# A change to a kernel

A Trainium2 kernel in raw Bass. Each change is traced through the code before it is run; then its result is given, and at the end why.

## The inputs

From the reference program:

~~~python
D_MODEL = 1024
BATCH = 1
SEQ = 1024
DEPTH = 2
DEC_BATCH = 8
DEC_SEQ = 1
PAST_LEN = 8192
PAGE_SIZE = 128
N_EVEN = (DEPTH + 1) // 2
N_ODD = DEPTH // 2
S5_WIDTH = D_MODEL // 2
S5_GROUP = 16
S5_GROUPS = S5_WIDTH // S5_GROUP
S5_STATE = 64
MLA_HEADS = 16
MLA_NOPE = 64
MLA_ROPE = 32
MLA_V = 64
MLA_Q_LORA = 384
MLA_KV_LORA = 256
MLA_THETA = 10000.0
MLA_SCALE = 1.0 / math.sqrt(MLA_NOPE + MLA_ROPE)
SWA_HEADS = 16
SWA_KV_HEADS = 4
SWA_HD = 64
SWA_GQ = SWA_HEADS // SWA_KV_HEADS
WINDOW = 128
ROT_DIM = SWA_HD // 4
ROPE_THETA = 500000.0
SWA_SCALE = 1.0 / math.sqrt(SWA_HD)
D_FF = 2816
CONV_W = 3
EPS = 1e-6
NEG = -1e30
Q_BLOCK = 128
EVEN_IN = S5_WIDTH + MLA_Q_LORA + MLA_KV_LORA + MLA_ROPE
EVEN_MIX = S5_WIDTH + MLA_HEADS * MLA_V
ODD_IN = (SWA_HEADS + 2 * SWA_KV_HEADS) * SWA_HD
ODD_MIX = SWA_HEADS * SWA_HD
kernel_name = 'hybrid_s5_mla_swa_convffn_step'
~~~

The reference program's inputs, by name, type and shape:

~~~text
x_prompt: float32 [1, 1024, 1024]
x_sample: float32 [8, 1, 1024]
page_table: int32 [8, 64]
state_s5_re: float32 [1, 8, 32, 64]
state_s5_im: float32 [1, 8, 32, 64]
cache_mla_ckv: float32 [1, 640, 128, 256]
cache_mla_krope: float32 [1, 640, 128, 32]
cache_swa_k: float32 [1, 8, 128, 4, 64]
cache_swa_v: float32 [1, 8, 128, 4, 64]
state_ffn_conv: float32 [2, 8, 2, 2816]
norm_mix: float32 [2, 1024]
norm_ffn: float32 [2, 1024]
final_norm: float32 [1024]
e_w_in: float32 [1, 1024, 1184]
e_s5_lam_re: float32 [1, 32, 64]
e_s5_lam_im: float32 [1, 32, 64]
e_s5_log_dt: float32 [1, 32]
e_s5_b_re: float32 [1, 32, 64, 16]
e_s5_b_im: float32 [1, 32, 64, 16]
e_s5_c_re: float32 [1, 32, 16, 64]
e_s5_c_im: float32 [1, 32, 16, 64]
e_s5_d: float32 [1, 512]
e_s5_w_glu: float32 [1, 512, 512]
e_s5_b_glu: float32 [1, 512]
e_q_norm: float32 [1, 384]
e_w_uq: float32 [1, 384, 16, 96]
e_kv_norm: float32 [1, 256]
e_w_uk: float32 [1, 256, 16, 64]
e_w_uv: float32 [1, 256, 16, 64]
e_w_out: float32 [1, 1536, 1024]
o_w_in: float32 [1, 1024, 1536]
o_sinks: float32 [1, 16]
o_w_out: float32 [1, 1024, 1024]
f_w_gate: float32 [2, 1024, 2816]
f_w_up: float32 [2, 1024, 2816]
f_conv_w: float32 [2, 3, 2816]
f_conv_b: float32 [2, 2816]
f_w_down: float32 [2, 2816, 1024]
~~~

## The kernel

This version passes the check below. Parts that the changes do not touch are left out, as marked.

~~~python
from contextlib import ExitStack
import numpy as np
import concourse.bass as bass
from concourse import mybir
F32 = mybir.dt.float32
F32R = mybir.dt.float32r
I32 = mybir.dt.int32
# ... lines 8 to 13 stand in the diff
T = 1024
NS = 8
NT = T + NS
TT = NT // 3
QB = T // P
DFF = 2816
KF = DFF // P
PAST = 8192
PAGE = 128
PAGES = PAST // PAGE
POOL_PAGES = 640
G5, W5, S5 = 32, 16, 64
NTILE5 = G5 * S5 // P
QL, KVL = 384, 256
H = 16
NOPE, ROPE, DV = 64, 32, 64
KVH, HD = 4, 64
EPS = 1e-6
CONST_LOADS = 4
SLAB_AT = 229344 - 2 * 2 * KD * P * 4
NEG = -1e30
MLA_SCALE = 1.0 / float(np.sqrt(NOPE + ROPE))
SWA_SCALE = 1.0 / float(np.sqrt(HD))
MAGIC = 12582912.0
class Chain:
    def __init__(self, eng, sem, start):
        self.eng, self.sem, self.n, self.local = eng, sem, start, 0
    def mark(self, ins):
        self.n = self.n + 1
        self.local += 1
        ins.then_inc(self.sem, 1)
    def settle(self):
        self.eng.wait_ge(self.sem, self.n)
    def link(self, ins):
        self.mark(ins)
        self.settle()
    def enter(self, i, per):
        self.base, self.local = self.n, 0
# ... lines 52 to 55 left out
class Slabs:
    def __init__(self, nc, sb, sem, ones):
        self.nc, self.ones = nc, ones
# ... lines 59 to 71 left out
    def load(self, sp, s, n, kc, src):
        sp.wait_ge(self.split_done[s], n + 1)
        sp.dma_start(self.raw[:, s, 0:kc, :], src).then_inc(self.raw_in[s], 16)
    def split(self, pool, s, n, kc):
# ... lines 76 to 79 left out
        one = self.ones[:, 0:1].unsqueeze(2).broadcast_to((P, kc, P))
        nc.gpsimd.tensor_tensor(hi, raw, one, ALU.mult).then_inc(self.hi_done[s], 1)
# ... lines 82 to 84 left out
    def products(self, pe, s, n, kc, x_hi, x_lo, before=()):
# ... lines 86 to 98 left out
def build(nc, A, O):
    with ExitStack() as outer:
        def scope(ctx):
            def sb(name, shape, dt=F32):
                return ctx.enter_context(nc.sbuf_tensor("sb_" + name, shape, dt))
# ... lines 104 to 106 left out
        def sem(name):
            return outer.enter_context(nc.semaphore(name))
        osb, _ = scope(outer)
        const_in = sem("const_in")
        ones = osb("ones", [P, P])
        slabs = Slabs(nc, osb, sem, ones)
        ident = osb("ident", [P, P])
# ... lines 114 to 126 left out
        V = nc.vector
# ... lines 128 to 132 left out
            def _(sp):
                sp.dma_start(ident[:, :], A["ident"]).then_inc(const_in, 16)
                sp.dma_start(swap16[:, :], A["swap16"]).then_inc(const_in, 16)
                sp.dma_start(gains[:, :], A["gains"]).then_inc(const_in, 16)
                sp.dma_start(gq[:, :], A["gq"]).then_inc(const_in, 16)
                sp.wait_ge(const_in, CONST_LOADS * 16)
            @block.vector
            def _(dve):
                nc.vector.memset(ones[:, :], 1.0)
                nc.vector.memset(eps[:, :], EPS)
                for s in range(2):
                    dve.sem_inc(slabs.split_done[s], 1)
                    dve.sem_inc(slabs.mm_done[s], 1)
                    dve.sem_inc(slabs.free[s], 1)
# ... lines 147 to 173 left out
        def norm_roots(act, i, dst, width):
            for t in range(3):
                act.wait_ge(norm_sum, 3 * i + t + 1)
                nc.scalar.activation(rstd[:, t * TT:(t + 1) * TT], dst(t), ACT.Sqrt,
                                     scale=1.0 / width, bias=eps[:, 0:1]).then_inc(norm_root, 1)
# ... lines 179 to 186 left out
        with ExitStack() as ctx:
# ... lines 188 to 193 left out
            n0 = slabs.take(5)
# ... lines 195 to 206 left out
                def _(pool):
                    with pool.Fori(0, 5) as i:
                        for s in range(2):
                            slabs.split(pool, s, i + n0, KD)
                @block.tensor
                def _(pe):
                    slabs.products(pe, 0, n0, KD, hi, lo, paced(pe, 0))
                    slabs.products(pe, 1, n0, KD, hi, lo, {
                        1: lambda: (norm_sums(pe, 0, acc, tot, 0), norm_sums(pe, 0, acc, tot, 1)),
                        4: lambda: norm_sums(pe, 0, acc, tot, 2)})
                    with pe.Fori(0, 4) as i:
                        for s in range(2):
                            slabs.products(pe, s, i + (n0 + 1), KD, hi, lo)
                @block.scalar
                def _(act):
                    for k in range(KD):
                        act.wait_ge(norm_x_in[k], 16)
                        norm_act(act, 0, k, x[:, k, :], gain(k), acc[:, :], sq[:, :])
                    norm_roots(act, 0, tot, D)
# ... lines 226 to 239 left out
        def root_mean(act, tot, width):
            act.wait_ge(qn_sum, qn_at["chunks"])
            nc.scalar.activation(rstd.rearrange("p (a b) -> p a b", a=3), tot[:, :, 0:TT], ACT.Sqrt,
                                 scale=1.0 / width, bias=eps[:, 0:1]).then_inc(qn_root, 1)
# ... lines 244 to 250 left out
        def norm_phase(name, x, kc, width, gain, plain, save=None):
            with ExitStack() as ctx:
# ... lines 253 to 255 left out
                n0, r0 = qn_at["chunks"], qn_at["roots"]
# ... lines 257 to 263 left out
                        def _(sp):
                            for k in range(kc):
                                sp.wait_ge(qn_y, y0 + k + 1)
                                store(sp, save(k), plain(k))
                    @block.scalar
                    def _(act):
                        for k in range(kc):
                            if k >= 2:
                                act.wait_ge(qn_sum, n0 + k - 1)
                            nc.scalar.activation(sq[:, k % 2, :], x(k), ACT.Square).then_inc(qn_sq, 1)
                        root_mean(act, tot, width)
                    @block.tensor
                    def _(pe):
                        sum_squares(pe, sq, tot, kc, n0)
                    @block.vector
                    def _(dve):
                        ch = Chain(dve, dve_chain, chain_at["dve"])
                        dve.wait_ge(qn_root, r0 + 1)
                        ch.link(nc.vector.reciprocal(rstd[:, :], rstd[:, :]))
                        for k in range(kc):
                            nc.vector.scalar_tensor_tensor(out=plain(k), in0=x(k), scalar=gain(k), in1=rstd[:, :],
                                                           op0=ALU.mult, op1=ALU.mult).then_inc(qn_y, 1)
                        chain_at["dve"] = ch.n
# ... lines 287 to 290 left out
        zsb, _ = scope(mid)
# ... lines 292 to 295 left out
        with ExitStack() as ctx:
# ... lines 297 to 324 left out
            s_done, s_read, h_done = sem("s5_s_done"), sem("s5_s_read"), sem("s5_h_done")
# ... lines 326 to 648 left out
                def _(sp):
                    sp.dma_start(wg[:, :, :, :], A["s5_wglu"].rearrange("m p k c -> p m k c")).then_inc(w_in, 16)
                    sp.dma_start(bg[:, :], A["s5_bglu"]).then_inc(w_in, 16)
# ... lines 652 to 663 left out
                def _(act):
                    act.wait_ge(w_in, 32)
                    for m in range(4):
                        act.wait_ge(mm_done, m + 1)
                        nc.scalar.activation(gate[:, m, :].rearrange("p (a b) -> p a b", a=3), out[:, m % 2, :, 0:TT],
                                             ACT.Sigmoid, bias=bg[:, m:m + 1]).then_inc(gate_done, 1)
                @block.vector
                def _(dve):
                    dve.wait_ge(mm_done, 4)
                    for m in range(4):
                        dve.wait_ge(gate_done, m + 1)
                        nc.vector.tensor_tensor(mix5[:, m, :], mix5[:, m, :], gate[:, m, :], ALU.mult)
# ... lines 676 to 680 left out
        dec_w_in, pages_in = sem("dec_w_in"), sem("dec_pages_in")
# ... lines 682 to 684 left out
        with ExitStack() as ctx:
# ... lines 686 to 688 left out
            rot_in, kr_sw, kr_done = sem("rot_in"), sem("kr_sw_done"), sem("kr_done")
# ... lines 690 to 692 left out
                def _(sp):
                    sp.dma_start(rot[:, :, :], A["rot_mla"]).then_inc(rot_in, 16)
                    store(sp, O["ckv"].rearrange("c p t -> p c t"), z[:, 7:9, :])
                    sp.wait_ge(kr_done, 1)
                    store(sp, O["krope"], z[0:ROPE, 9, :])
                    sp.wait_ge(out_sem, stores[0])
                @block.tensor
                def _(pe):
                    for t in range(3):
                        last = nc.tensor.matmul(sw[0:ROPE, t, 0:TT], swap16[0:ROPE, 0:ROPE],
                                                z[0:ROPE, 9, t * TT:(t + 1) * TT], start=True, stop=True)
                    last.then_inc(kr_sw, 1)
                @block.vector
                def _(dve):
                    ch = Chain(dve, dve_chain, chain_at["dve"])
                    dve.wait_ge(rot_in, 16)
                    nc.vector.tensor_tensor(t1[:, :], z[0:ROPE, 9, :], rot[0:ROPE, 0, :], ALU.mult)
                    dve.wait_ge(kr_sw, 1)
                    ch.link(nc.vector.tensor_tensor(split3(t2[:, :]), sw[0:ROPE, :, 0:TT], split3(rot[0:ROPE, 1, :]), ALU.mult))
                    nc.vector.tensor_tensor(z[0:ROPE, 9, :], t1[:, :], t2[:, :], ALU.add).then_inc(kr_done, 1)
                    chain_at["dve"] = ch.n
        HG, QK = 4, NOPE + ROPE
        with ExitStack() as ctx:
# ... lines 716 to 720 left out
            prob, probT = sb("mla_prob", [P, 2, T]), sb("mla_probT", [P, 2, QB, P])
            mx, nmx, rs, rinv = (sb("mla_" + n, [P, 4]) for n in ("mx", "nmx", "rs", "rinv"))
# ... lines 723 to 726 left out
            s_done, mx_done, exp_done = sem("mla_s"), sem("mla_mx"), sem("mla_exp")
            t_done, ta_ev, td_ev = sem("mla_t"), sem("mla_ta_ev"), sem("mla_td_ev")
            pv_done, o_done = sem("mla_pv"), sem("mla_o")
            UNITS, NPROJ = 32, 10
            units = [(hp, qb, hh) for hp in range(2) for qb in (0, 7, 1, 6, 2, 5, 3, 4) for hh in range(2)]
            batches = []
# ... lines 733 to 737 left out
            NB = len(batches)
# ... lines 739 to 743 left out
            with nc.Block() as block:
# ... lines 745 to 755 left out
                def _(pe):
                    pe.sem_inc(proj, 1)
                    MM = nc.tensor.matmul
                    with pe.Fori(0, 4) as gi:
# ... lines 760 to 799 left out
                        def scores(u):
# ... lines 801 to 804 left out
                            for c0 in range(0, n, 512):
                                c1 = min(n, c0 + 512)
# ... lines 807 to 809 left out
                        def turn(u):
# ... lines 811 to 819 left out
                        def values(u):
# ... lines 821 to 847 left out
                def _(act):
                    act.sem_inc(ta_ev, 1)
                    with act.Fori(0, 4) as gi:
# ... lines 851 to 860 left out
                        for v in (1, 3):
                            act.wait_ge(proj, gi * NPROJ + (8 + v))
                            nc.scalar.copy(vg[:, 2 * v:2 * v + 2, :], v2(bank[:, 7, :])).then_inc(act_ev, 1)
                        def exponential(u):
                            hp, qb, hh = units[u]
                            act.wait_ge(mx_done, gi * UNITS + (u + 1))
                            if u >= 2:
                                act.wait_ge(t_done, gi * NB + (of_unit(u - 2)[-1] + 1))
                            nc.scalar.activation(prob[:, u % 2, 0:(qb + 1) * P],
                                                 bank[:, 2 * (u % 2):2 * (u % 2) + 2, :].rearrange("p a b -> p (a b)")[:, 0:(qb + 1) * P],
                                                 ACT.Exp, scale=MLA_SCALE, bias=nmx[:, u % 4:u % 4 + 1],
                                                 accum_out=rs[:, u % 4:u % 4 + 1]).then_inc(exp_done, 1)
                        def turned(u):
                            for b in of_unit(u):
                                if b % 2 == 0:
                                    _, b0, nb = batches[b]
                                    act.wait_ge(t_done, gi * NB + (b + 1))
                                    if u >= 2:
                                        act.wait_ge(pv_done, gi * UNITS + (u - 1))
                                    nc.scalar.copy(probT[:, u % 2, b0:b0 + nb, :],
                                                   bank[:, 4, 0:nb * P].rearrange("p (a b) -> p a b", b=P)).then_inc(ta_ev, 1)
                        def outputs(pr):
                            (hp, qb, _), b = units[2 * pr], of_pair(pr)
                            if b % 2 == 0:
                                act.wait_ge(t_done, gi * NB + (b + 1))
                                nc.scalar.copy(mixa[:, bass.ds(gi * 2 + hp, 1), qb * P:(qb + 1) * P],
                                               bank[:, 4:5, 0:P]).then_inc(ta_ev, 1)
# ... lines 888 to 896 left out
                def _(dve):
                    ch = Chain(dve, dve_chain, chain_at["dve"])
                    V = nc.vector
                    dve.sem_inc(o_done, 1)
                    dve.sem_inc(td_ev, 1)
                    V.tensor_copy(kg[NOPE:QK, :, :], z[0:ROPE, 9, 0:T].unsqueeze(1).broadcast_to((ROPE, HG, T)))
                    dve.wait_ge(mask_in, 16)
                    n0 = ch.n
                    PER = 1 + 3 * UNITS
                    with dve.Fori(0, 4) as gi:
# ... lines 907 to 928 left out
                        V.tensor_copy(qs[:, bass.ds(gi * HG, HG), :], qg[:, :, T:NT]).then_inc(qs_done, 1)
                        def maximum(u):
# ... lines 931 to 934 left out
                            dve.wait_ge(s_done, gi * UNITS + (u + 1))
                            ch.link(V.tensor_tensor(diag, diag, mask[:, 1, :], ALU.add))
                            ch.link(V.tensor_reduce(mx[:, c], s[:, 0:(qb + 1) * P], AX, ALU.max))
                            V.tensor_scalar(nmx[:, c], mx[:, c], -MLA_SCALE, None, ALU.mult).then_inc(mx_done, 1)
                        def normalise(u):
# ... lines 940 to 943 left out
                            dve.wait_ge(pv_done, gi * UNITS + (u + 1))
                            if pr >= 2:
                                dve.wait_ge(t_done, gi * NB + (of_pair(pr - 2) + 1))
# ... lines 947 to 949 left out
                        def turned(u):
                            for b in of_unit(u):
                                if b % 2 == 1:
                                    _, b0, nb = batches[b]
                                    dve.wait_ge(t_done, gi * NB + (b + 1))
                                    if u >= 2:
                                        dve.wait_ge(pv_done, gi * UNITS + (u - 1))
                                    V.tensor_copy(probT[:, u % 2, b0:b0 + nb, :],
                                                  bank[:, 5, 0:nb * P].rearrange("p (a b) -> p a b", b=P)).then_inc(td_ev, 1)
                        def outputs(pr):
                            (hp, qb, _), b = units[2 * pr], of_pair(pr)
                            if b % 2 == 1:
                                dve.wait_ge(t_done, gi * NB + (b + 1))
                                V.tensor_copy(mixa[:, bass.ds(gi * 2 + hp, 1), qb * P:(qb + 1) * P],
                                              bank[:, 5:6, 0:P]).then_inc(td_ev, 1)
                        maximum(0)
                        for u in range(UNITS + 2):
                            if u + 1 < UNITS:
                                maximum(u + 1)
                            if 1 <= u <= UNITS:
                                normalise(u - 1)
                            if u < UNITS:
                                turned(u)
                            if u >= 3 and u % 2 == 1:
                                outputs((u - 3) // 2)
# ... lines 975 to 1041 stand in the diff
                            m = MM(bank[:, 6, (c * H + h) * NS:(c * H + h + 1) * NS], wukT[:, h, c * P:(c + 1) * P],
                                   qs[0:NOPE, h, :], start=True, stop=True)
                    m.then_inc(pe_i, 1)
                    pe.wait_ge(dve_i, 1)
                    for n in range(NS):
                        for half in range(2):
                            MM(bank[0:H, n // 2, (n % 2) * KVL + half * P:(n % 2) * KVL + (half + 1) * P],
                               cn[:, half, n, :], ident[:, :], start=True, stop=True)
                            MM(bank[0:H, 7, n:n + 1], ql[:, half, n, :], z[:, 7 + half, T + n:T + n + 1],
                               start=half == 0, stop=False)
                        m = MM(bank[0:H, 7, n:n + 1], qr4[0:ROPE, n, :], z[0:ROPE, 9, T + n:T + n + 1],
# ... lines 1053 to 1117 stand in the diff
                    nc.tensor.transpose(bank[:, 5, 0:NS], top.rearrange("p a h -> p (a h)"), ident[0:NS, 0:NS]).then_inc(pe_i, 1)
                    pe.wait_ge(dve_i, 5)
                    MM(bank[:, 4, 0:NS * H], ones[:, :], lsel.rearrange("p n h -> p (n h)"), start=True, stop=True)
                    for n in range(NS):
                        for half in range(2):
                            m = MM(bank[:, 0, (half * NS + n) * H:(half * NS + n + 1) * H],
                                   o_all[:, n, half * P:(half + 1) * P], sel[:, :], start=True, stop=True)
                    m.then_inc(pe_i, 1)
                    pe.wait_ge(dve_i, 6)
                    for h in range(H):
                        for c in range(2):
# ... lines 1129 to 1256 stand in the diff
                    ch.link(V.tensor_copy(top[:, :, :], top8[:, :].unsqueeze(1).broadcast_to((NS, 4, HP))))
                    dve.sem_inc(dve_i, 1)
                    dve.wait_ge(pe_i, 4)
                    V.tensor_tensor(wts[:, :], m_all[:, :], bank[:, 5, 0:NS], ALU.subtract).then_inc(act_i, 1)
                    dve.wait_ge(act_i, 2)
                    ch.link(V.tensor_tensor(l_all[:, :], l_all[:, :], wts[:, :], ALU.mult))
                    V.tensor_tensor(lsel[:, :, :], l_all[:, :].unsqueeze(2).broadcast_to((P, NS, H)),
                                    sel[:, :].unsqueeze(1).broadcast_to((P, NS, H)), ALU.mult)
                    ch.link(V.tensor_tensor(o_all[:, :, :], o_all[:, :, :], wts[:, :].unsqueeze(2).broadcast_to((P, NS, KVL)),
                                            ALU.mult))
                    dve.sem_inc(dve_i, 1)
                    dve.wait_ge(pe_i, 5)
                    nh = lambda ap: ap.rearrange("p (n h) -> p n h", h=H)
                    ch.link(V.reciprocal(rtot[:, :, :], nh(bank[:, 4, 0:NS * H])))
                    for c in range(2):
                        m = V.tensor_tensor(olat[:, c], nh(bank[:, 0, c * NS * H:(c + 1) * NS * H]), rtot[:, :, :], ALU.mult)
                    ch.link(m)
                    dve.sem_inc(dve_i, 1)
                    dve.wait_ge(pe_i, 6)
                    V.tensor_copy(mixa[:, :, T:NT], bank[:, 1, 0:8 * NS].rearrange("p (a n) -> p a n", n=NS))
                    chain_at["dve"] = ch.n
        mid.close()
# ... lines 1279 to 1286 left out
        def ffn_sp(sp, layer, n):
            sp.dma_start(taps[:, :, :], A["f_taps"][layer]).then_inc(ffn_small_in, 16)
            sp.dma_start(past[:, :, :, :], A["f_past"][layer]).then_inc(ffn_small_in, 16)
            c0 = 0
            for gs in GROUPS:
# ... lines 1292 to 1300 left out
                n, c0 = n + gs + KD // 2, c0 + gs
# ... lines 1302 to 1332 left out
        def ffn_act(act, layer, n):
            k0 = layer * KF
            for gs in GROUPS:
                with act.Fori(0, gs) as ci:
# ... lines 1337 to 1342 left out
                    nc.scalar.copy(a_hi[:, bass.ds(ci, 1), :], a[:, :]).then_inc(ffn_ahi_done, 1)
                n, k0 = n + gs + KD // 2, k0 + gs
        def ffn_dve(dve, ch, layer, n, x, last):
            if layer == 0:
                dve.sem_inc(ffn_alo_done, 1)
# ... lines 1348 to 1350 left out
            c0 = 0
            for grp, gs in enumerate(GROUPS):
                base_n, k0 = ch.n, layer * KF + c0
                with dve.Fori(0, gs) as ci:
# ... lines 1355 to 1357 left out
                    old = lambda q: past[:, bass.ds(f, 1), q, :].rearrange("p a b -> p (a b)")
                    dve.wait_ge(slabs.mm_done[0], ci + (n + 2))
                    ch.link(V.tensor_tensor(v3(g[:, 2:]), slabs.out[:, 0, :, 0:TT], v3(rstd), ALU.mult))
                    dve.sem_inc(slabs.free[0], 1)
# ... lines 1362 to 1398 left out
                n, c0 = n + KD // 2, c0 + gs
# ... lines 1400 to 1478 left out
                def _(pool):
                    out_pool(pool, 3, n_out)
                    ffn_pool(pool, n_ffn)
                    with pool.Fori(0, 6) as i:
                        for s in range(2):
                            slabs.split(pool, s, i + n_in, KD)
# ... lines 1485 to 1554 left out
        with ExitStack() as ctx:
# ... lines 1556 to 1559 left out
            kT = slabs.raw
# ... lines 1561 to 1569 left out
            prob, probT = at("swa_prob", 12, [P, 2, 4, 2 * P]), at("swa_probT", 14, [P, 2, 2, 4 * P])
            mx, m4, nm, dsm, rs, es, den, rinv = (sb("swa_" + n, [P, 2, 4]) for n in
# ... lines 1572 to 1574 left out
            s_done, mx_done, prob_done = sem("swa_s_done"), sem("swa_mx_done"), sem("swa_prob_done")
            exp_done = sem("swa_exp_done")
            t_done = sem("swa_t_done")
            ta_ev, td_ev = sem("swa_ta_ev"), sem("swa_td_ev")
# ... lines 1579 to 1581 left out
            UN = len(units)
# ... lines 1583 to 1681 left out
                    def outputs(i, j):
                        s, p, half = units[j]
                        c0 = 4 * p + 2 * half
                        act.wait_ge(pv_done, i * UN + (j + 3))
                        nc.scalar.copy(mix1[:, c0:c0 + 2, bass.ds(i * 2 * P + s * P, P)],
                                       bank[:, 6 + j % 2, 0:2 * P].rearrange("p (a q) -> p a q", a=2)).then_inc(o_ev, 1)
# ... lines 1688 to 1759 left out
            NH = NS * H
# ... lines 1761 to 1768 left out
                def _(sp):
                    sp.dma_start(vc[:, :, :, :], A["swa_v"]).then_inc(in1, 16)
# ... lines 1771 to 1803 left out
                def _(act):
                    act.wait_ge(dv1, 4)
                    for buf in (s_sb, pn, es1):
                        m = nc.scalar.activation(buf[:, :], buf[:, :], ACT.Exp)
                    m.then_inc(ac1, 1)
# ... lines 1809 to 1876 left out
                def _(pool):
                    out_pool(pool, 2, n_out)
                    ffn_pool(pool, n_ffn)
# ... lines 1880 to 1890 left out
                def _(act):
                    out_parts(act, src1[0], 0, n_out)
                    out_parts(act, src1[1], 1, n_out)
                    out_norm_act(act, 3, n_out + 4, gain_of(3))
                    norm_roots(act, 3, tot, D)
                    ffn_act(act, 1, n_ffn)
                    out_norm_act(act, 4, n_end - 4, None)
                    norm_roots(act, 4, end, D)
# ... lines 1899 to 1926 left out
    half = width // 2
# ... lines 1928 to 1936 left out
    A = {"x": x.reshape(KD, P, NT)}
# ... lines 1938 to 1996 left out
def kernel(**inputs):
# ... lines 1998 to 2002 left out
    A = {k: nc.dram_tensor(k, v.shape, _mybir.dt.from_np(v.dtype), kind="ExternalInput").ap() for k, v in arrays.items()}
# ... lines 2004 to 2007 left out
    R = {k: np.asarray(r["out_" + k]) for k in outs}
    y = R["y"].reshape(D, NT).T
    ckv = R["ckv"].reshape(KVL, NT).T
    kr = R["krope"].T
# ... lines 2012 to 2022 left out
~~~

## The check

Each version is built for the chip and then run in the instruction-level simulator with its race detector on. The run must end, and the outputs must be finite and agree with the reference within bounds. A version can fail by a data race, a semaphore race, a deadlock, NaN or inf, wrong values, a read of memory that it has not written, or a refusal by the build. The simulator fills memory that was never written with NaN and refuses most reads of bytes that still belong to an earlier tile.

## Change 1, to the kernel above

~~~diff
--- before.py
+++ after.py
@@ -8,6 +8,7 @@
 ALU = mybir.AluOpType
 ACT = mybir.ActivationFunctionType
 AX = mybir.AxisListType.X
+AXY = mybir.AxisListType.XY
 P = 128
 D = 1024
 KD = D // P
@@ -975,67 +976,54 @@
                         assert ch.local == PER, ch.local
                     chain_at["dve"] = n0 + 4 * PER
         rotary.close()
-        NCH, CP = 8, 8
-        NQ = CP // 4
-        SLOTS = 4
-        CW = KVL + ROPE
-        HP = 32
+        UP, GP, HP = 16, 4, 32
+        NU, CKS, CW = PAGES // UP, 3, KVL + ROPE
+        NJ = CW // 32
+        WU = NS * NU
         with ExitStack() as ctx:
             sb, ps = scope(ctx)
             page_row = sb("dec_page_row", [1, NS * PAGES], I32)
             ql, qr4 = sb("dec_ql", [P, 2, NS, H]), sb("dec_qr4", [P, NS, H])
-            qc, qd = sb("dec_qc", [P, 2, HP]), sb("dec_qd", [P, 4, HP])
+            qall, qc = sb("dec_qall", [P, NS, KVL // 32, H]), sb("dec_qc", [P, 2, NJ, HP])
             cn = sb("dec_cn", [P, 2, NS, H])
-            ck = sb("dec_ck", [P, SLOTS, CP, CW])
-            kr = sb("dec_kr", [P, 2, CP, ROPE])
-            kT = sb("dec_kT", [P, NQ, P])
-            cT = sb("dec_cT", [P, NQ, 2, 4, P])
-            prob, probT = sb("dec_prob", [P, 2, NQ * P]), sb("dec_probT", [P, 2, NQ * P])
-            m_all, l_all, o_all = sb("dec_m", [P, NS]), sb("dec_l", [P, NS]), sb("dec_o", [P, NS, KVL])
+            ck = sb("dec_ck", [P, CKS, UP, CW])
+            ckT = sb("dec_ckT", [P, 2, UP, CW])
+            flat = lambda c0, c1: z[:, c0:c1, :].rearrange("p a t -> p (a t)")
+            prob = flat(0, 2)[:, 0:2 * GP * P].rearrange("p (x a t) -> p x a t", x=2, a=GP)
+            probT = flat(2, 4)[:, 0:2 * GP * P].rearrange("p (x a t) -> p x a t", x=2, a=GP)
+            o_all = flat(4, 6)[:, 0:NS * KVL].rearrange("p (n c) -> p n c", n=NS)
+            m_all, l_all = sb("dec_m", [P, NS]), sb("dec_l", [P, NS])
             cmax, mnew = sb("dec_cmax", [P, 1]), sb("dec_mnew", [P, 1])
             nbias, drop, decay, rs = (sb("dec_" + n, [P, 2]) for n in ("nbias", "drop", "decay", "rs"))
             top8, top, wts = sb("dec_top8", [NS, HP]), sb("dec_top", [NS, 4, HP]), sb("dec_w", [P, NS])
             lsel, rtot, olat = sb("dec_lsel", [P, NS, H]), sb("dec_rtot", [P, NS, H]), sb("dec_olat", [P, 2, NS, H])
             bank = ps("dec_bank", [P, 8, 512])
-            page_in = [sem(f"dec_page_in{q}") for q in range(SLOTS * NQ)]
+            page_in = [sem(f"dec_page_in{q}") for q in range(CKS * 4)]
             pe_i, dve_i, act_i = sem("dec_pe_i"), sem("dec_dve_i"), sem("dec_act_i")
-            kr_done, q_ready, mx_done = sem("dec_kr_done"), sem("dec_q_ready"), sem("dec_mx")
-            ta_ev, td_ev = sem("dec_ta_ev"), sem("dec_td_ev")
-            s_done = sem("dec_s")
-            p_done, pt_done, o_ev = sem("dec_p"), sem("dec_pt"), sem("dec_o_ev")
-            pt_ev = sem("dec_pt_ev")
-            pv_done = sem("dec_pv")
-            t_done = sem("dec_t")
-            batches = []
-            for c in range(NCH):
-                batches.append((c, None, 0))
-                batches += [(c, q, half) for q in range(NQ) for half in range(2)]
-            NB = len(batches)
-            assert NB % 4 == 0
-            index = batches.index
-            V = nc.vector
-            def previous(n, c, before):
-                return (n, c - 1) if c else None if before is None else (before, NCH - 1)
+            q_ready, q_copied, turned, mx_done = sem("dec_q_ready"), sem("dec_q_copied"), sem("dec_turned"), sem("dec_mx")
+            s_done, p_done, pt_done, pt_ev = sem("dec_s"), sem("dec_p"), sem("dec_pt"), sem("dec_pt_ev")
+            pv_done, o_ev = sem("dec_pv"), sem("dec_o_ev")
+            quads = [slice(32 * b, 32 * b + 32) for b in range(4)]
+            def fetch(eng, kind, w, g):
+                if w >= CKS:
+                    eng.wait_ge(pv_done, w - CKS + 1)
+                _, numbers = nc.values_load_multi_w_load_instructions(
+                    page_row[0:1, w * UP + g * GP:w * UP + (g + 1) * GP], engines=[kind], min_val=0, max_val=POOL_PAGES - 1,
+                    skip_runtime_bounds_check_because="page numbers name pages of the pool")
+                for q, page in enumerate(numbers):
+                    eng.dma_start(ck[:, w % CKS, g * GP + q, :], A["cache"][bass.ds(page, 1)].rearrange("a s c -> s (a c)")
+                                  ).then_inc(page_in[(w % CKS) * 4 + g], 16)
             with nc.Block() as block:
                 @block.sync
                 def _(sp):
                     sp.dma_start(page_row[:, :], A["pages"].rearrange("(o n) p -> o (n p)", o=1)).then_inc(pages_in, 16)
                     sp.wait_ge(pages_in, 16)
-                    with sp.Fori(0, NS) as n:
-                        for c in range(NCH):
-                            sp.wait_ge(pv_done, n * NCH + (c + 1))
-                            _, numbers = nc.values_load_multi_w_load_instructions(
-                                page_row[0:1, bass.ds(n * PAGES + c * CP, CP)], engines=[mybir.EngineType.SP],
-                                min_val=0, max_val=POOL_PAGES - 1,
-                                skip_runtime_bounds_check_because="page numbers name pages of the pool")
-                            for pg, page in enumerate(numbers):
-                                sp.dma_start(ck[:, c % SLOTS, pg, :], A["cache"][bass.ds(page, 1)].rearrange("a s c -> s (a c)")
-                                             ).then_inc(page_in[(c % SLOTS) * NQ + pg // 4], 16)
+                    for w in range(WU):
+                        for g in range(3):
+                            fetch(sp, mybir.EngineType.SP, w, g)
                 @block.tensor
                 def _(pe):
                     MM = nc.tensor.matmul
-                    pe.sem_inc(pv_done, 4)
-                    pe.sem_inc(pt_done, 2)
                     pe.wait_ge(dec_w_in, 48)
                     for h in range(H):
                         for c in range(2):
@@ -1053,65 +1041,41 @@
                                start=False, stop=True)
                     m.then_inc(pe_i, 1)
                     pe.wait_ge(dve_i, 2)
-                    def turn(n, c, q):
-                        if q is None:
-                            pe.wait_ge(kr_done, n * NCH + (c + 1))
-                        for half in range(1 if q is None else 2):
-                            b = index((c, q, half))
-                            pe.wait_ge([ta_ev, td_ev][b % 2], n * (NB // 2) + (b // 2 + 1))
-                            for k in range(NQ if q is None else 4):
-                                src = (kr[:, c % 2, 4 * k:4 * k + 4, :].rearrange("p a b -> p (a b)") if q is None else
-                                       ck[:, c % SLOTS, 4 * q + k, half * P:(half + 1) * P])
-                                m = nc.tensor.transpose(bank[:, b % 4, k * P:(k + 1) * P], src, ident[:, :])
-                            m.then_inc(t_done, 1)
-                    def scores(n, c, q):
-                        if q == 0:
-                            b = index((c, None, 0))
-                            pe.wait_ge([ta_ev, td_ev][b % 2], n * (NB // 2) + (b // 2 + 3))
-                            pe.wait_ge(p_done, n * NCH + (c + 1))
-                            if c == 0:
-                                pe.wait_ge(q_ready, n + 1)
-                        for half in range(2):
-                            b = index((c, q, half))
-                            pe.wait_ge([ta_ev, td_ev][b % 2], n * (NB // 2) + (b // 2 + 3))
-                        s = bank[:, 4 + c % 2, q * P:(q + 1) * P]
-                        MM(s, qd[:, :, :].rearrange("p a h -> p (a h)"), kT[:, q, :], start=True, stop=False)
-                        for k in range(4):
-                            for half in range(2):
-                                m = MM(s[HP * k:HP * (k + 1), :], qc[:, half, :], cT[:, q, half, k, :],
-                                       start=False, stop=half == 1)
+                    def scores(w):
+                        if w % NU == 0:
+                            pe.wait_ge(q_ready, w // NU + 1)
+                        pe.wait_ge(turned, w + 1)
+                        if w:
+                            pe.wait_ge(p_done, w)
+                        x = w % 2
+                        for j in range(NJ):
+                            for g in range(4):
+                                for b in range(4):
+                                    m = MM(bank[quads[g], b, 0:P], qc[quads[b], (w // NU) % 2, j, :],
+                                           ckT[quads[b], x, g * GP:(g + 1) * GP, 32 * j:32 * j + 32],
+                                           start=j == 0, stop=j == NJ - 1)
                         m.then_inc(s_done, 1)
-                    def turn_probs(n, c):
-                        pe.wait_ge(p_done, n * NCH + (c + 3))
-                        pe.wait_ge(pt_ev, n * NCH + (c + 1))
-                        for q in range(NQ):
-                            m = nc.tensor.transpose(bank[:, 7, q * P:(q + 1) * P], prob[:, c % 2, q * P:(q + 1) * P], ident[:, :])
+                    def weighted(w):
+                        x = w % 2
+                        pe.wait_ge(p_done, w + 1)
+                        if w >= 2:
+                            pe.wait_ge(pt_ev, w - 1)
+                        for q in range(GP):
+                            m = nc.tensor.transpose(bank[:, 4 + x, q * P:(q + 1) * P], prob[:, x, q, :], ident[:, :])
                         m.then_inc(pt_done, 1)
-                    def values(n, c):
-                        pe.wait_ge(pt_ev, n * NCH + (c + 2))
-                        pe.wait_ge(o_ev, n * NCH + (c + 2))
-                        for q in range(NQ):
-                            for k in range(4):
-                                m = MM(bank[HP * k:HP * (k + 1), 6, 0:KVL], probT[:, c % 2, q * P + HP * k:q * P + HP * (k + 1)],
-                                       ck[:, c % SLOTS, 4 * q + k, 0:KVL], start=q == 0, stop=q == NQ - 1)
+                        pe.wait_ge(pt_ev, w + 1)
+                        if w >= 2:
+                            pe.wait_ge(o_ev, w - 1)
+                        for q in range(GP):
+                            for g in range(4):
+                                m = MM(bank[quads[g], 6 + x, 0:KVL], probT[:, x, q, quads[g]],
+                                       ck[:, w % CKS, g * GP + q, 0:KVL], start=q == 0, stop=q == GP - 1)
                         m.then_inc(pv_done, 1)
-                    def sample(n, before):
-                        for c in range(NCH):
-                            prev = previous(n, c, before)
-                            turn(n, c, None)
-                            turn(n, c, 0)
-                            if prev:
-                                turn_probs(*prev)
-                            turn(n, c, 1)
-                            scores(n, c, 0)
-                            if prev:
-                                values(*prev)
-                            scores(n, c, 1)
-                    sample(0, None)
-                    with pe.Fori(0, NS - 1) as n:
-                        sample(n + 1, n)
-                    turn_probs(NS - 1, NCH - 1)
-                    values(NS - 1, NCH - 1)
+                    scores(0)
+                    for w in range(1, WU):
+                        scores(w)
+                        weighted(w - 1)
+                    weighted(WU - 1)
                     pe.wait_ge(dve_i, 3)
                     nc.tensor.transpose(bank[0:NS, 7, 0:P], m_all[:, :], ident[:, :]).then_inc(pe_i, 1)
                     pe.wait_ge(dve_i, 4)
@@ -1129,128 +1093,104 @@
                             m = MM(bank[(h % 2) * DV:(h % 2 + 1) * DV, 1, (h // 2) * NS:(h // 2 + 1) * NS],
                                    wuv[:, c, h * DV:(h + 1) * DV], olat[:, c, :, h], start=c == 0, stop=c == 1)
                     m.then_inc(pe_i, 1)
-                @block.gpsimd
-                def _(pool):
-                    one = ones[:, 0:ROPE].unsqueeze(1).broadcast_to((P, CP, ROPE))
-                    with pool.Fori(0, NS) as n:
-                        for c in range(NCH):
-                            for quad in range(NQ):
-                                pool.wait_ge(page_in[(c % SLOTS) * NQ + quad], n * 128 + (c // SLOTS + 1) * 64)
-                            pool.wait_ge(s_done, n * NCH * NQ + (c * NQ + 1))
-                            nc.gpsimd.tensor_tensor(kr[:, c % 2], ck[:, c % SLOTS, :, KVL:CW], one, ALU.mult).then_inc(kr_done, 1)
-                def read_out(eng, copy, n, parity, c, q, sem_ev):
-                    for half in range(1 if q is None else 2):
-                        b = index((c, q, half))
-                        if b % 2 != parity:
-                            continue
-                        eng.wait_ge(t_done, n * NB + (b + 1))
-                        eng.wait_ge(s_done, n * NCH * NQ + (c * NQ + (4 if q is None else q + 3)))
-                        dst = kT[:, :, :] if q is None else cT[:, q, half, :, :]
-                        copy(dst, bank[:, b % 4, 0:(NQ if q is None else 4) * P].rearrange("p (a b) -> p a b", b=P)).then_inc(sem_ev, 1)
+                by_block = lambda ap: ap.rearrange("p n (a j) h -> p a n j h", a=2)
                 @block.scalar
                 def _(act):
-                    act.sem_inc(ta_ev, 2)
-                    act.sem_inc(p_done, 2)
-                    act.sem_inc(pt_ev, 1)
-                    def exponential(n, c):
-                        act.wait_ge(mx_done, n * NCH + (c + 1))
-                        act.wait_ge(pt_done, n * NCH + (c + 1))
-                        act.wait_ge(o_ev, n * NCH + (c + 1))
-                        k = slice(c % 2, c % 2 + 1)
-                        nc.scalar.activation(prob[:, c % 2, :], bank[:, 4 + c % 2, 0:NQ * P], ACT.Exp, scale=MLA_SCALE,
-                                             bias=nbias[:, k], accum_out=rs[:, k])
+                    act.wait_ge(pages_in, 16)
+                    for w in range(CKS):
+                        fetch(act, mybir.EngineType.Activation, w, 3)
+                    act.wait_ge(dve_i, 1)
+                    for b in range(2, 4):
+                        for j in range(4):
+                            m = nc.scalar.copy(by_block(qall[quads[b]])[:, :, :, j, :], ql[quads[j]])
+                    m.then_inc(q_copied, 1)
+                    act.wait_ge(dve_i, 2)
+                    for w in range(WU):
+                        x, k = w % 2, slice(w % 2, w % 2 + 1)
+                        act.wait_ge(mx_done, w + 1)
+                        if w >= 2:
+                            act.wait_ge(pt_done, w - 1)
+                            act.wait_ge(o_ev, w - 1)
+                        nc.scalar.activation(prob[:, x].rearrange("p a (b t) -> p b a t", b=4),
+                                             bank[:, 0:4, 0:P].rearrange("p b (a t) -> p b a t", a=GP),
+                                             ACT.Exp, scale=MLA_SCALE, bias=nbias[:, k], accum_out=rs[:, k])
                         nc.scalar.activation(decay[:, k], drop[:, k], ACT.Exp, scale=MLA_SCALE).then_inc(p_done, 1)
-                    def turned_probs(n, c):
-                        act.wait_ge(pt_done, n * NCH + (c + 3))
-                        act.wait_ge(pv_done, n * NCH + (c + 3))
-                        nc.scalar.copy(probT[:, c % 2, :], bank[:, 7, 0:NQ * P]).then_inc(pt_ev, 1)
-                    def sample(n, before):
-                        for c in range(NCH):
-                            prev = previous(n, c, before)
-                            read_out(act, nc.scalar.copy, n, 0, c, None, ta_ev)
-                            if prev:
-                                exponential(*prev)
-                            read_out(act, nc.scalar.copy, n, 0, c, 0, ta_ev)
-                            if prev:
-                                turned_probs(*prev)
-                            read_out(act, nc.scalar.copy, n, 0, c, 1, ta_ev)
-                    act.wait_ge(dve_i, 2)
-                    sample(0, None)
-                    with act.Fori(0, NS - 1) as n:
-                        sample(n + 1, n)
-                    exponential(NS - 1, NCH - 1)
-                    turned_probs(NS - 1, NCH - 1)
+                        act.wait_ge(pt_done, w + 1)
+                        if w >= 2:
+                            act.wait_ge(pv_done, w - 1)
+                        nc.scalar.copy(probT[:, x].rearrange("p a t -> p (a t)"), bank[:, 4 + x, :]).then_inc(pt_ev, 1)
+                        if w >= 1 and w + CKS - 1 < WU:
+                            fetch(act, mybir.EngineType.Activation, w + CKS - 1, 3)
                     act.wait_ge(act_i, 1)
                     nc.scalar.activation(wts[:, :], wts[:, :], ACT.Exp, scale=MLA_SCALE).then_inc(act_i, 1)
                 @block.vector
                 def _(dve):
                     ch = Chain(dve, dve_chain, chain_at["dve"])
-                    dve.sem_inc(td_ev, 2)
-                    dve.sem_inc(s_done, 4)
-                    dve.sem_inc(o_ev, 2)
                     for j in range(4):
                         V.tensor_copy(qr4[32 * j:32 * j + 32, :, :], qs[NOPE:QK, :, :].rearrange("p h n -> p n h"))
                     for c in range(2):
                         V.tensor_copy(cn[:, c], z[:, 7 + c, T:NT].unsqueeze(2).broadcast_to((P, NS, H)))
-                    V.memset(qc[:, :, :], 0.0)
-                    V.memset(qd[:, :, :], 0.0)
+                    V.memset(qc[:, :, :, :], 0.0)
                     V.memset(m_all[:, :], NEG)
                     V.memset(l_all[:, :], 0.0)
                     V.memset(o_all[:, :, :], 0.0)
                     dve.wait_ge(pe_i, 1)
                     ch.link(V.tensor_copy(ql[:, :, :, :], bank[:, 6, 0:2 * H * NS].rearrange("p (c h n) -> p c n h", c=2, h=H)))
                     dve.sem_inc(dve_i, 1)
+                    for b in range(2):
+                        for j in range(4):
+                            m = V.tensor_copy(by_block(qall[quads[b]])[:, :, :, j, :], ql[quads[j]])
+                    ch.mark(m)
                     dve.wait_ge(pe_i, 2)
                     V.tensor_copy(m_all[0:H, :], bank[0:H, 7, 0:NS])
                     V.memset(l_all[0:H, :], 1.0)
                     ch.link(V.tensor_copy(o_all[0:H, :, :].rearrange("p (a b) c -> p a (b c)", b=2), bank[0:H, 0:4, :]))
                     dve.sem_inc(dve_i, 1)
+                    dve.wait_ge(q_copied, 1)
                     def queries(n):
-                        dve.wait_ge(s_done, n * NCH * NQ + 4)
-                        V.tensor_copy(qc[:, :, 0:H], ql[:, :, bass.ds(n, 1), :].rearrange("p c o h -> p c (o h)"))
-                        for j in range(4):
-                            m = V.tensor_copy(qd[32 * j:32 * j + 32, j:j + 1, 0:H], qr4[32 * j:32 * j + 32, bass.ds(n, 1), :])
-                        m.then_inc(q_ready, 1)
-                    def maximum(n, c):
-                        k, old = slice(c % 2, c % 2 + 1), m_all[:, bass.ds(n, 1)]
-                        dve.wait_ge(s_done, n * NCH * NQ + ((c + 1) * NQ + 4))
-                        ch.link(V.tensor_reduce(cmax[:, :], bank[:, 4 + c % 2, 0:NQ * P], AX, ALU.max))
+                        V.tensor_copy(qc[:, n % 2, 0:NJ - 1, 0:H], qall[:, n, :, :])
+                        V.tensor_copy(qc[:, n % 2, NJ - 1, 0:H], qr4[:, n, :]).then_inc(q_ready, 1)
+                    def turn(w, groups):
+                        for g in groups:
+                            dve.wait_ge(page_in[(w % CKS) * 4 + g], (w // CKS + 1) * 16 * GP)
+                            m = V.transpose(ckT[:, w % 2, g * GP:(g + 1) * GP, :].rearrange("p a c -> p (a c)"),
+                                            ck[:, w % CKS, g * GP:(g + 1) * GP, :].rearrange("p a c -> p (a c)"))
+                        if 3 in groups:
+                            m.then_inc(turned, 1)
+                    def maximum(w):
+                        n, k = w // NU, slice(w % 2, w % 2 + 1)
+                        old = m_all[:, n:n + 1]
+                        dve.wait_ge(s_done, w + 1)
+                        ch.link(V.tensor_reduce(cmax[:, :], bank[:, 0:4, 0:P], AXY, ALU.max))
                         ch.link(V.tensor_tensor(mnew[:, :], cmax[:, :], old, ALU.max))
                         V.tensor_tensor(drop[:, k], old, mnew[:, :], ALU.subtract)
                         V.tensor_scalar(nbias[:, k], mnew[:, :], -MLA_SCALE, None, ALU.mult).then_inc(mx_done, 1)
-                        dve.wait_ge(mx_done, n * NCH + (c + 1))
+                        dve.wait_ge(mx_done, w + 1)
                         V.tensor_tensor(old, mnew[:, :], mnew[:, :], ALU.max)
-                    def outputs(n, c):
-                        k = slice(c % 2, c % 2 + 1)
-                        dve.wait_ge(pv_done, n * NCH + (c + 5))
-                        one = lambda ap: ap.rearrange("p o c -> p (o c)")
-                        V.scalar_tensor_tensor(out=l_all[:, bass.ds(n, 1)], in0=l_all[:, bass.ds(n, 1)], scalar=decay[:, k],
+                    def outputs(w):
+                        n, k = w // NU, slice(w % 2, w % 2 + 1)
+                        dve.wait_ge(pv_done, w + 1)
+                        if w:
+                            dve.wait_ge(o_ev, w)
+                        V.scalar_tensor_tensor(out=l_all[:, n:n + 1], in0=l_all[:, n:n + 1], scalar=decay[:, k],
                                                in1=rs[:, k], op0=ALU.mult, op1=ALU.add)
-                        V.scalar_tensor_tensor(out=one(o_all[:, bass.ds(n, 1), :]), in0=one(o_all[:, bass.ds(n, 1), :]),
-                                               scalar=decay[:, k], in1=bank[:, 6, 0:KVL],
-                                               op0=ALU.mult, op1=ALU.add).then_inc(o_ev, 1)
-                    def sample(n, before):
-                        for c in range(NCH):
-                            prev = previous(n, c, before)
-                            if prev:
-                                maximum(*prev)
-                            if c == 0:
-                                queries(n)
-                            for q in (None, 0, 1):
-                                read_out(dve, V.tensor_copy, n, 1, c, q, td_ev)
-                            if prev:
-                                outputs(*prev)
-                    LINKS = 2
-                    sample(0, None)
-                    n0 = ch.n
-                    with dve.Fori(0, NS - 1) as n:
-                        ch.n, ch.local = n0 + n * (NCH * LINKS), 0
-                        sample(n + 1, n)
-                        assert ch.local == NCH * LINKS, ch.local
-                    ch.n = n0 + (NS - 1) * NCH * LINKS
-                    maximum(NS - 1, NCH - 1)
-                    outputs(NS - 1, NCH - 1)
+                        V.scalar_tensor_tensor(out=o_all[:, n, :], in0=o_all[:, n, :], scalar=decay[:, k],
+                                               in1=bank[:, 6 + w % 2, 0:KVL], op0=ALU.mult, op1=ALU.add).then_inc(o_ev, 1)
+                    turn(0, (0, 1, 2, 3))
+                    queries(0)
+                    for w in range(WU):
+                        if w + 1 < WU:
+                            turn(w + 1, (0, 1))
+                        maximum(w)
+                        if w % NU == NU - 1 and w + 1 < WU:
+                            queries(w // NU + 1)
+                        if w + 1 < WU:
+                            turn(w + 1, (2, 3))
+                        if w:
+                            outputs(w - 1)
+                    outputs(WU - 1)
                     ch.link(V.tensor_copy(cmax[:, :], mnew[:, :]))
+                    dve.wait_ge(o_ev, WU)
                     dve.sem_inc(dve_i, 1)
                     dve.wait_ge(pe_i, 3)
                     ch.link(V.tensor_reduce(top8[:, :], bank[0:NS, 7, 0:P].rearrange("p (a h) -> p h a", a=4), AX, ALU.max))
~~~

### Trace

1. Hunks in order.
 - Header: adds `AXY`.
 - Declarations: `UP, GP, HP = 16, 4, 32`, `NU = 4`, `CKS = 3`, `NJ = 9`, `WU = 32`. `ck` has 3 slots of 16 pages. New are `ckT`, `qall` and a two-slot `qc`. `prob`, `probT` and `o_all` become views of `z`. Semaphores become `q_copied`, `turned` and 12 `page_in`; `V = nc.vector` is removed.
 - SP: static loop of `fetch` for groups 0 to 2. ACT fetches group 3.
 - PE: `scores` into banks 0-3, transposes into 4+x, values into 6+x.
 - Pool block removed. ACT: copies to `qall`, exponentials, `probT` copies.
 - DVE: 32x32 `V.transpose`, `maximum`, `outputs`, `queries`.

2. Space and names. `ck` is 3*16*288*4 = 55296 bytes, `ckT` 36864, `qall` 4096, `qc` 2304. The buffers they replace, with the moved `prob`, `probT` and `o_all`, were about 61 KB, so growth is about 37 KB per partition. The other allocations are left out, so no total can be formed. `V` still exists: `V = nc.vector` stands in `build` itself. Removed names such as `NCH`, `NQ` and `kT` have no printed later use before a new definition.

3. Are the `z` views safe? `flat(0, 2)` holds 2*1032 = 2064 elements. `prob` takes 1024, `probT` 1024 of chunks 2-3, `o_all` 2048 of chunks 4-5. By `EVEN_IN`, chunks 0-3 are S5 input and 4-6 the query lora, both consumed before `qs` and `mix5` exist. The reads made here under the name `z` are `z[:, 7 + half, ...]` and `z[0:ROPE, 9, ...]`, which are chunks 7 to 9. `o_all` gets a memset. `prob` and `probT` are wholly written (512 columns per slot) before PE reads them. No overlap with the reads of chunks 7 to 9 remains.

4. Does the transposed layout give the right dot product? Each group is [128, 4*288 = 1152], 36 blocks of 32. `ckT[32b+i, page, 32j+k]` is token 32b+k, feature 32j+i. `qc[32b+i, ., j, h]` must be query feature 32j+i in every quadrant. With `(a j)`, a=2, block a*4+j gets `ql[quads[j]]` at half a, feature 128a+32j+i, which matches. Block 8 is `qr4`, replicated over four quadrants, and cache columns 256:288 are the rope part. Shapes agree: `by_block(...)[:, :, :, j, :]` is [32,2,8,16], as is `ql[quads[j]]`.

5. Matmul legality and accumulation bits. K=32 at partitions 0/32/64/96 and output at 32g: the Trainium skill's TensorE page admits 0/32/64/96 for both positions. Row tile b always writes bank b, so different row tiles never share a bank. A group is (quadrant g, bank b), one per bank x quadrant, so `start=j == 0` clears nothing of another, although the j loop is outermost and 16 groups are open together. The values matmuls have one group per quadrant of bank 6+x. Both hold under the zero-region rule of the skill's PSUM page.

6. Exponential layout. Input `p b (a t) -> p b a t` is [P,4,4,32]; output `prob[:, x]` as `p a (b t) -> p b a t` has the same shape. So prob at row 32g+h, page a, token 32b+t is right. After the transpose, `probT[:, x, q, quads[g]]` multiplies `ck[..., g*GP+q, 0:KVL]`, page g*4+q. Rows 16-31 of each quadrant see zero queries from the `qc` memset and stay finite.

7. Fetch counts. Window w adds 4*16 = 64 to `page_in[(w%3)*4+g]`; the wait is `(w // CKS + 1) * 16 * GP`: w=0 64, w=3 128, w=30 704. One engine owns each semaphore (SP for g<3, ACT for g=3). Can window w+3 increment early? It waits `pv_done` w+1, which follows `scores(w)`, hence `turned` and the DVE wait. The same chain protects slot contents from overwrite: both readers of `ck`, the DVE transpose and the PE values, precede it. Page index `w * UP + g * GP` ends at 512 = NS*PAGES.

8. `ckT` and `qc` reuse. `turn(w+1, (0, 1))` writes slot (w+1)%2, last read by `scores(w-1)`. `maximum(w-1)`, earlier on DVE, waited `s_done` w. At w=1, `turn(2)` writes slot 0 after `maximum(0)` waited `s_done` 1. `queries(n+1)` writes the slot of n-1, finished four windows before. The `qall` quadrants 2-3 come from ACT and are gated by `dve.wait_ge(q_copied, 1)`; quadrants 0-1 carry `ch.mark`, covered by the following `ch.link`.

9. PSUM ordering. `scores(w)` waits `p_done` w, after ACT read banks 0-3; ACT itself waited `mx_done`, after the DVE reduce, so no two engines meet in these banks. Transposes for w into bank 4+x wait `pt_ev` w-1; values into 6+x wait `o_ev` w-1. Initial uses of banks 0-3 and 6-7 are read before `dve_i` 2, which PE waits for. The tail writes bank 7 after `dve_i` 3, behind `o_ev` 32.

10. Small vectors. `rs` and `decay` slot x are rewritten at w after `o_ev` w-1, meaning `outputs(w-2)` is done. `drop` and `nbias` are rewritten after `s_done` w+1, which implies `p_done` w. `prob[x]` waits `pt_done` w-1, `probT[x]` waits `pv_done` w-1. `outputs` waits its predecessor's `o_ev` before reading `l_all` and `o_all`.

11. Is there a cycle? The ACT stream could stall on its own fetch. At iteration w it fetches w+2 and waits `pv_done` w, i.e. `weighted(w-1)`. That needs `p_done` w and `pt_ev` w, both already given. In iteration w, `pt_done` w+1 needs `scores(w+1)`, thus group 3 of window w+1, fetched at iteration w-1 or among the first three. First trip: w=0 needs window 1, preloaded. Middle: w=2 needs window 3, fetched at w=1. Last: w=30 needs 31, fetched at w=29. DVE's `turn(w+1)` needs `pv_done` w-1, already met by `outputs(w-2)`. PE order `scores(w)`, `weighted(w-1)` agrees with DVE's. No cycle.

12. Builder risks. `fetch` is unrolled 96 times on SP and 32 on ACT, four page registers each; the allocator is not shown. The old code unrolled 64 values on SP. fp32 `V.transpose` by 32x32 blocks on SBUF agrees with the skill's VectorE page. Four-dimensional operands fit three free dimensions.

13. Forecast: no fault found. The riskiest new access is the DMA into a reused `ck` slot from two queues, closed by `eng.wait_ge(pv_done, w - CKS + 1)`. What remains open is the unseen space total and register use, so a pass is expected.

Verdict before the run: it passes the check (chance of passing: 79 in 100).

### Result

The version passed the check.

## Why change 1 passed

A near version failed with a data race:

~~~text
PsumBankConflict: PSUM bank conflict (core 0): PE WRITE(ps_dec_bank) and the earlier Activation READ(ps_dec_bank) both use PSUM bank 0, partitions 0-31, and nothing orders them: the earlier instruction is Activation instruction #357 and engine PE is only synchronized with Activation instructions through #356.
Prior Instruction I-12386 : ACT Activation wait:S[dec_mx]>=1 out=[dt.float32@sb_z_set:[[10320, 128], [32, 4], [128, 4], [1, 32]], dt.float32@sb_dec_rs_set:[[2, 128], [1, 1]]] in=[dt.float32@ps_dec_bank_set:[[4096, 128], [512, 4], [1, 128]], dt.float32@sb_dec_nbias_set:[[2, 128], [1, 1]], 0.10206207261596577, 0] func=ActivationFunctionType.Exp 
[cut]
~~~

From that version to this one:

~~~diff
--- before.py
+++ after.py
@@ -1046,11 +1046,11 @@
                             pe.wait_ge(q_ready, w // NU + 1)
                         pe.wait_ge(turned, w + 1)
-                        if w >= 2:
-                            pe.wait_ge(p_done, w - 1)
+                        if w:
+                            pe.wait_ge(p_done, w)
                         x = w % 2
                         for j in range(NJ):
                             for g in range(4):
                                 for b in range(4):
-                                    m = MM(bank[quads[g], b, x * P:(x + 1) * P], qc[quads[b], (w // NU) % 2, j, :],
+                                    m = MM(bank[quads[g], b, 0:P], qc[quads[b], (w // NU) % 2, j, :],
                                            ckT[quads[b], x, g * GP:(g + 1) * GP, 32 * j:32 * j + 32],
                                            start=j == 0, stop=j == NJ - 1)
@@ -1113,5 +1113,5 @@
                             act.wait_ge(o_ev, w - 1)
                         nc.scalar.activation(prob[:, x].rearrange("p a (b t) -> p b a t", b=4),
-                                             bank[:, 0:4, x * P:(x + 1) * P].rearrange("p b (a t) -> p b a t", a=GP),
+                                             bank[:, 0:4, 0:P].rearrange("p b (a t) -> p b a t", a=GP),
                                              ACT.Exp, scale=MLA_SCALE, bias=nbias[:, k], accum_out=rs[:, k])
                         nc.scalar.activation(decay[:, k], drop[:, k], ACT.Exp, scale=MLA_SCALE).then_inc(p_done, 1)
@@ -1162,5 +1162,5 @@
                         old = m_all[:, n:n + 1]
                         dve.wait_ge(s_done, w + 1)
-                        ch.link(V.tensor_reduce(cmax[:, :], bank[:, 0:4, (w % 2) * P:(w % 2 + 1) * P], AXY, ALU.max))
+                        ch.link(V.tensor_reduce(cmax[:, :], bank[:, 0:4, 0:P], AXY, ALU.max))
                         ch.link(V.tensor_tensor(mnew[:, :], cmax[:, :], old, ALU.max))
                         V.tensor_tensor(drop[:, k], old, mnew[:, :], ALU.subtract)
~~~

The weakest place is the score banks. Every window's `scores(w)` writes `bank[quads[g], b, 0:P]` for b 0 to 3, the same four banks that ACT's Exp and DVE's `tensor_reduce` read for the window before. What keeps them apart is `pe.wait_ge(p_done, w)` under `if w:`. `p_done` is incremented by the `decay` activation, issued on ACT after the Exp, and that Exp waited `mx_done` w, which follows the reduce. So PE enters the banks only after both readers of window w-1.

The near version gave odd and even windows different columns, `x * P:(x + 1) * P`, and waited only `p_done, w - 1` from w = 2. Columns did not matter: its message names a PE write and the Exp waiting `S[dec_mx]>=1`, which is window 0, both in "PSUM bank 0, partitions 0-31", with PE synchronized only through Activation #356, one short of #357. The PE write is likely in `scores(1)`, which had no `p_done` wait; the message does not print it.

The deciding rule is the PSUM page's: two engines may not be in one bank and quadrant at once, even at disjoint columns. The message applies the same rule. The page reports the collision measured on trn2; no run of this kernel on a chip is shown.

The trace in hindsight. Step 9 decided it: "`scores(w)` waits `p_done` w, after ACT read banks 0-3", with the reduce covered through `mx_done`. That is the line the near version lacked.

Step 13 ranks the `ck` slot DMA as the riskiest access; the near run shows the score banks to be at least as exposed.

Step 8's "At w=1, `turn(2)` writes slot 0 after `maximum(0)` waited `s_done` 1" recounts correctly, and so do 64, 128 and 704 in step 7.

Steps 2 and 12 left the space total and the register use open, because the lines that decide them are not printed; the build settles both. Step 3 took the contents of `z` from `EVEN_IN` and left-out phases; the pass supports only that the views do no harm here.

To carry over. When a change lets one engine fill PSUM for the next step while another still reads the last, check the wait per bank and quadrant; separate columns of one bank do not separate the engines.
